# A change to a kernel

A Trainium2 kernel in raw Bass. Each change is traced through the code before it is run; then its result is given, and at the end why.

## The inputs

From the reference program:

~~~python
D_MODEL = 1024
BATCH = 1
SEQ = 256
DEPTH = 2
CHUNK = 64
Q_BLOCK = 128
PLE_DIM = 256
MLA_HEADS = 16
MLA_Q_LORA = D_MODEL // 2
MLA_KV_LORA = D_MODEL // 4
MLA_NOPE = 128
MLA_ROPE = 64
MLA_V = 128
ROPE_THETA = 10000.0
GLA_HEADS = 4
GLA_QK = D_MODEL // 2
GLA_VD = D_MODEL
GLA_DK = GLA_QK // GLA_HEADS
GLA_DV = GLA_VD // GLA_HEADS
GLA_GATE_RANK = 16
GLA_TAU = 16.0
D_FF = 2816
CONV_W = 3
N_MLA = (DEPTH + 1) // 2
N_GLA = DEPTH // 2
DN_ALPHA = (2 * DEPTH) ** 0.25
DN_BETA = (8 * DEPTH) ** -0.25
EPS = 1e-5
NEG_INF = -1e30
N_META = 16
N_A = DEPTH // 2
N_B = DEPTH - N_A
N_HEADS = 8
HEAD_DIM = D_MODEL // N_HEADS
CONV_WIDTH = 3
BLOCK = 128
PAD = (-N_META) % BLOCK
LN_EPS = 1e-5
DEEPNORM_ALPHA = (2 * DEPTH) ** 0.25
DEEPNORM_BETA = (8 * DEPTH) ** -0.25
NEG_INF_2 = -1e30
_drawn_inputs = setup_inputs
def setup_inputs(seed=0):
    out = dict(first_inputs(seed))
    for name, value in second_inputs(seed + 1).items():
        if name != "x":
            out[name + "_2"] = value
    return out
def setup_inputs(seed=0):
    import zlib
    import numpy as np
    out = dict(_drawn_inputs(seed))
    spreads = {}
    factors = {'mla_q_norm': 8.0,
     'mla_kv_norm': 8.0,
     'mla_w_uk': 2.784,
     'gla_b_a': 5.992,
     'gla_o_norm': 33.534,
     'ln1_g': 3.667,
     'ln1_b': 3.928,
     'ln2_g': 3.893,
     'ln2_b': 3.982,
     'ffn_conv_b': 8.0,
     'ple_b_gate': 54.844,
     'f_bias_2': 60.552}
    for name, (base, spread) in spreads.items():
        noise = np.random.default_rng([zlib.crc32(name.encode()), seed]).standard_normal(out[name].shape)
        drawn = base * np.exp(spread * noise) if base else spread * noise
        out[name] = __import__('jax').numpy.asarray(drawn.astype(out[name].dtype))
    for name, factor in factors.items():
        out[name] = (out[name] * factor).astype(out[name].dtype)
    return out
~~~

## The kernel

This version passes the check below. Parts that the changes do not touch are left out, as marked.

~~~python
from contextlib import ExitStack
import numpy as np
import concourse.bass as bass
from concourse import mybir
F32 = mybir.dt.float32
F32R = mybir.dt.float32r
I32 = mybir.dt.int32
ALU = mybir.AluOpType
ACT = mybir.ActivationFunctionType
AX_X = mybir.AxisListType.X
P = 128
D = 1024
KD = D // P
SEQ = 256
META = 16
T = META + SEQ
TOK = slice(META, T)
FF = 2816
NF = FF // P
UNIT = 8 * P
BANKS = 4
SLOTS = 7
AHEAD = 4
CHUNK = 64
ALPHA = 4 ** 0.25
EPS = 1e-5
NEG = -1e30
MLA_SCALE = 192 ** -0.5
ATT_SCALE = 128 ** -0.5
GLA_SCALE = 128 ** -0.5
# ... lines 31 to 40 stand in the diff
           ("kv_k", 8), ("kv_v", 8), ("kv_f", 1),
           ("up4", 44), ("down4", 22), ("att_q", 8), ("att_o", 8), ("up5", 44), ("down5", 22)]
BASE = {}
UNITS = 0
# ... lines 45 to 50 stand in the diff
    X_SPLIT[_s] = 8 * _i
H_SPLIT = {}
_c = 0
for _s, _n in (("mla", 16), ("ffn0", NF), ("gla", 8), ("ffn1", NF), ("ffn2", NF), ("conv", 8),
               ("ffn3", NF), ("ffn4", NF), ("att", 8), ("ffn5", NF)):
    H_SPLIT[_s] = _c
    _c += _n
# ... lines 58 to 64 left out
for _name, _n in VECS:
# ... lines 66 to 68 left out
CCOL = {}
NCON = 0
for _name, _n in CONSTS:
# ... lines 72 to 84 left out
    return slice(0, T) if f in (2, 3) else TOK
def build(nc, stream, xT, metaT, pT, pos, params, consts, causal, wa2, out):
    ctx = ExitStack()
    with ctx:
        def sb(name, shape, dt=F32):
            return ctx.enter_context(nc.sbuf_tensor(name, shape, dt))
        def sem(name):
            return ctx.enter_context(nc.semaphore(name))
        raw_at = -(-nc.sbuf_base // 32) * 32
        raw = sb("raw", [P, SLOTS, UNIT])
        w_hi = sb("w_hi", [P, SLOTS, UNIT], F32R)
        w_lo = nc.alloc_sbuf_tensor_at("w_lo", [P, SLOTS, UNIT], F32R, offset=raw_at)
# ... lines 97 to 101 left out
        b_hi = sb("b_hi", [P, KD, T], F32R)
        b_lo = sb("b_lo", [P, KD, T], F32R)
        mask_c = nc.alloc_sbuf_tensor_at("mask_c", [P, 8, 416], F32, offset=b_at)
        h_hi = sb("h_hi", [P, NF, T], F32R)
        h_lo = sb("h_lo", [P, NF, T], F32R)
# ... lines 107 to 117 left out
        ps = ctx.enter_context(nc.psum_tensor("ps", [P, 8, 512], F32))
# ... lines 119 to 125 left out
        ident = con[:, CCOL["ident"]:CCOL["ident"] + P]
        suffix = con[:, CCOL["suffix"]:CCOL["suffix"] + P]
        swap = con[:, CCOL["swap"]:CCOL["swap"] + P]
# ... lines 129 to 134 left out
        qn = view(work, 0, 8, SEQ)
        kn = view(work, 2048, 8, SEQ)
        vm = view(work, 4096, 2, 1024)
        qr = view(work, 6144, 4, SEQ)
# ... lines 139 to 154 left out
        qr_raw = view(yf, 0, 4, SEQ)
        qr_t = view(yf, 1024, 4, SEQ)
# ... lines 157 to 166 left out
        cosT = view(tmp, 0, SEQ)
        sinT = view(tmp, 256, SEQ)
        krm = view(tmp, 512, 2, SEQ)
        mask_m = view(tmp, 1024, 384)
        posf = view(tmp, 1408, SEQ)
        posi = view(tmp, 1664, SEQ).bitcast(I32)
        sm_m = view(tmp, 1408, 2, 384)
        pt_m = view(tmp, 2176, 2, 384)
# ... lines 175 to 195 left out
        w_lo_ready = sem("w_lo_ready")
        unit_done = sem("unit_done")
        in_x, in_meta, in_pos, in_par, in_con, in_p, in_causal, in_wa2, out_done = (
            sem(n) for n in ("in_x", "in_meta", "in_pos", "in_par", "in_con", "in_p", "in_causal", "in_wa2", "out_done"))
        zeroed = sem("zeroed")
# ... lines 201 to 203 left out
        h_hi_ready = sem("h_hi_ready")
        h_split = sem("h_split")
# ... lines 206 to 208 left out
        y_ready = sem("y_ready")
# ... lines 210 to 233 left out
        c_split = sem("c_split")
        kr_swapped = sem("kr_swapped")
        kr_ready = sem("kr_ready")
        q_copied = sem("q_copied")
        qr_copied = sem("qr_copied")
        qr_swapped = sem("qr_swapped")
        qr_ready = sem("qr_ready")
        k_copied = sem("k_copied")
        v_copied = sem("v_copied")
        scores = sem("scores")
        maxed = sem("maxed")
        exped = sem("exped")
        probs = sem("probs")
# ... lines 247 to 252 stand in the diff
        up_tap = sem("up_tap")
        h_ready = sem("h_ready")
        p_hi = sem("p_hi")
        p_split = sem("p_split")
        pp_copied = sem("pp_copied")
# ... lines 258 to 301 left out
        def each_unit(phase, body, n=None, first=0):
            n = n or dict(PHASES)[phase]
            base = BASE[phase] + first
            for i in range(n):
                body(base + i, (base + i) % BANKS, i, i // 2, i % BANKS)
        block = ctx.enter_context(nc.Block())
# ... lines 308 to 314 stand in the diff
                load(u)
            for u in range(SLOTS, UNITS):
                sp.wait_ge(unit_done, u - SLOTS + 1)
                load(u)
            for n in range(KD):
                sp.wait_ge(x_ready, 9 * (KD - 1) + n + 1)
                sp.dma_start(out[n * P:(n + 1) * P, :], x[:, n, TOK]).then_inc(out_done, 16)
            sp.wait_ge(out_done, 16 * KD)
        @block.scalar
        def _(act):
            def hi(u):
                if u < UNITS:
                    act.wait_ge(w_landed[u % SLOTS], 16 * (u // SLOTS + 1))
                    nc.scalar.activation(w_hi[:, u % SLOTS, :], raw[:, u % SLOTS, :], ACT.Copy).then_inc(w_hi_ready, 1)
            def hi_next(u):
                hi(u + AHEAD)
            steps = [0]
            def link(ins):
                steps[0] += 1
                ins.then_inc(act_step, 1)
                act.wait_ge(act_step, steps[0])
            def squares(k, tiles, cols):
                for n in tiles:
                    act.wait_ge(y_ready, KD * k + n + 1)
                    nc.scalar.activation(sq[:, n, cols], y[:, n, cols], ACT.Square).then_inc(sq_ready, 1)
            cell = [0]
            def spare(func):
                at = cell[0]
                cell[0] += 1
                nc.scalar.activation(idle[0:1, at:at + 1], ones1[0:1, 0:1], func)
            def warm(func):
                spare(func)
# ... lines 347 to 360 left out
            def exponentials(a, w0, w1, sm):
                at = 4 * (a % 2)
                act.wait_ge(maxed, a + 1)
                for b, part in ((0, slice(0, w0)), (1, slice(w0, w0 + w1))):
# ... lines 365 to 384 stand in the diff
                conv = f in CONV_FFNS
                def up(u, slot, i, j, r):
                    jb = r // 2
                    if conv:
                        act.wait_ge(unit_done, u + 1)
                        tap, done = ((f_tg, gate_tap), (f_tu, up_tap))[r % 2]
                        nc.scalar.activation(tap[:, jb, 0:n_cols], ps[:, slot, 0:n_cols], ACT.Identity,
# ... lines 392 to 398 left out
                    else:
                        hi_next(u)
                        if r % 2 == 0:
                            act.wait_ge(unit_done, u + 1)
                            nc.scalar.activation(f_act[:, jb, 0:n_cols], ps[:, slot, 0:n_cols], ACT.Silu).then_inc(gated, 1)
                    if r % 2 == 1:
                        act.wait_ge(h_ready, f * NF + j + 1)
                        nc.scalar.activation(h_hi[:, bass.ds(j, 1), cw], f_h[:, jb:jb + 1, 0:n_cols],
                                             ACT.Copy).then_inc(h_hi_ready, 1)
# ... lines 408 to 435 left out
            def embedding(l):
                warm(ACT.Sigmoid)
                u = BASE[f"gate{l}"]
                for n in range(KD):
                    slot = (u + n) % BANKS
# ... lines 441 to 453 left out
            def plain(phase, k, cw, per=1):
                early = 3 if per == 1 else 0
                for i in range(early):
                    hi_next(BASE[phase] + i)
                last = dict(PHASES)[phase] - 1
                for i in range(last + 1):
                    if early <= i < last or i == last and per > 1:
                        hi_next(BASE[phase] + i)
                    if i == last - 1 and per == 1:
                        hi_next(BASE[phase] + last)
                    if i % per == per - 1:
                        squares(k, [i // per], cw)
# ... lines 466 to 473 left out
            for n in range(KD):
                nc.scalar.activation(a_hi[:, n, TOK], x[:, n, TOK], ACT.Copy).then_inc(x_hi_ready, 1)
# ... lines 476 to 478 left out
            nc.scalar.activation(b_hi[:, :, 0:META], x[:, :, 0:META], ACT.Copy).then_inc(meta_split, 1)
            act.wait_ge(zeroed, 2)
            u = BASE["mla_in"]
            for n in range(7):
                act.wait_ge(unit_done, u + n + 1)
                if n < 6:
                    nc.scalar.activation(c_raw[:, n, :], ps[:, (u + n) % BANKS, 0:SEQ], ACT.Copy).then_inc(c_copied, 1)
                    nc.scalar.activation(c_sq[:, n, :], ps[:, (u + n) % BANKS, 0:SEQ], ACT.Square).then_inc(c_copied, 1)
                else:
                    nc.scalar.activation(kr_raw, ps[:, (u + n) % BANKS, 0:SEQ], ACT.Copy).then_inc(c_copied, 1)
                if n < 6:
                    hi_next(u + n)
                if n == 2:
                    act.wait_ge(rope_arg, 1)
                    nc.scalar.activation(sinT, sinT, ACT.Sin).then_inc(rope_tab, 1)
                    nc.scalar.activation(cosT, cosT, ACT.Sin).then_inc(rope_tab, 1)
                    warm(ACT.Sqrt)
            act.wait_ge(c_var, 2)
            nc.scalar.activation(row_c, row_c, ACT.Sqrt).then_inc(c_std, 1)
            for n in range(6):
# ... lines 499 to 533 stand in the diff
            projected(0, 0)
            layer_norm(LN["ffn0"], TOK, BASE["proj0"] + 1)
            projected(0, 1)
            embedding(0)
# ... lines 538 to 547 left out
            for m in range(2):
                nc.scalar.activation(g_k[:, m, :], ps[:, m, :], ACT.Copy).then_inc(gk_copied, 1)
# ... lines 550 to 692 left out
        def _(pool):
            steps = [0]
            def sums(k, tiles, cw):
                for n in range(1, tiles):
# ... lines 697 to 699 left out
                    for acc, src in ((acc1, y), (acc2, sq)):
                        first = src[:, 0, cw] if n == 1 else acc[:, cw]
# ... lines 702 to 718 left out
        def _(dve):
# ... lines 720 to 724 left out
            def lo_next(u):
                lo(u + AHEAD)
            steps = [0]
            def link(*ins):
                steps[0] += 1
                ins[-1].then_inc(dve_step, 1)
                dve.wait_ge(dve_step, steps[0])
# ... lines 732 to 778 left out
            def masked(t, first, w0, w1, sm, mask, mla):
                a = first + t
                at, bank = 4 * (a % 2), 4 + a % 2
                dve.wait_ge(scores, a + 1)
                held = 2 if mla else 3
                if t >= held:
                    dve.wait_ge(turned, a - held + 1)
                if mla:
                    link(nc.vector.scalar_tensor_tensor(sm[:, sm_at(a), :], ps[:, bank, 0:w0 + w1], MLA_SCALE, mask,
                                                        ALU.mult, ALU.add))
                else:
                    nc.vector.scalar_tensor_tensor(sm[:, sm_at(a), 0:w0], ps[:, bank, 0:w0],
                                                   cq_col[:, 0, t:t + 1], mask[:, t, 0:w0], ALU.add, ALU.add)
                    link(nc.vector.scalar_tensor_tensor(sm[:, sm_at(a), w0:w0 + w1], ps[:, bank, w0:w0 + w1],
                                                        cq_col[:, 1, t:t + 1], mask[:, t, w0:w0 + w1],
                                                        ALU.add, ALU.add))
# ... lines 795 to 808 stand in the diff
                link(nc.vector.reciprocal(cols[:, 8 + at:10 + at], cols[:, at + 2:at + 4]))
                nc.vector.tensor_scalar(sm[:, sm_at(a), 0:w0], sm[:, sm_at(a), 0:w0], cols[:, 8 + at:9 + at], None, ALU.mult)
                nc.vector.tensor_scalar(sm[:, sm_at(a), w0:w0 + w1], sm[:, sm_at(a), w0:w0 + w1],
                                        cols[:, 9 + at:10 + at], None, ALU.mult).then_inc(probs, 1)
            def mixed_low(a, h_count, n, bank):
                dve.wait_ge(h_hi_ready, h_count)
                nc.vector.tensor_tensor(h_lo[:, n, TOK], ps[:, bank, 0:SEQ], h_hi[:, n, TOK].bitcast(F32),
                                        ALU.subtract).then_inc(h_split, 1)
            def ffn(f):
# ... lines 818 to 821 left out
                def taps(t, jb, slot, i, dve_count):
                    w = COL["conv_w"] + 3 * f * 2 * NF
                    nc.vector.scalar_tensor_tensor(t[:, jb, 1:SEQ], ps[:, slot, 0:SEQ - 1],
                                                   par[:, bass.ds(w + 2 * NF + i, 1)], t[:, jb, 1:SEQ],
                                                   ALU.mult, ALU.add).then_inc(tapped, 1)
# ... lines 827 to 829 left out
                def up(u, slot, i, j, r):
                    jb = r // 2
                    if r % 2 == 0:
                        if conv:
                            dve.wait_ge(gate_tap, f * NF + j + 1)
                            taps(f_tg, jb, slot, i, f * 2 * NF + i + 1).then_inc(gate_conv, 1)
# ... lines 836 to 924 left out
            def plain(phase, k, cw, per=1):
                n_units = dict(PHASES)[phase]
                early = 3 if per == 1 else 0
                for i in range(early):
                    lo_next(BASE[phase] + i)
                for i in range(n_units):
                    u = BASE[phase] + i
                    if i % per == per - 1:
                        ahead = i >= 5
                        for back in reversed(range(per)):
                            if ahead:
                                lo_next(u - back)
                        dve.wait_ge(unit_done, u + 1)
                        residual(k, i // per, (u - per + 1) % BANKS, cw)
                        for back in reversed(range(per)):
                            if i - back >= early and not ahead:
                                lo_next(u - back)
# ... lines 942 to 983 left out
            nc.vector.tensor_scalar(row_c[:, 0:2], c_summed[:, 0:2], 1.0 / 512, EPS, ALU.mult, ALU.add).then_inc(c_var, 1)
            nc.vector.tensor_scalar(row_c[:, 2:4], c_summed[:, 2:4], 1.0 / 256, EPS, ALU.mult, ALU.add).then_inc(c_var, 1)
# ... lines 986 to 988 left out
            for n in range(7):
                if n < 6:
                    g = pcol("q_norm", n) if n < 4 else pcol("kv_norm", n - 4)
                    nc.vector.scalar_tensor_tensor(c_raw[:, n, :], c_raw[:, n, :], g, ps[:, 6, SEQ * (n // 4):SEQ * (n // 4 + 1)],
                                                   ALU.mult, ALU.mult).then_inc(c_normed, 1)
                if n > 0:
                    dve.wait_ge(c_hi, n)
                    nc.vector.tensor_tensor(b_lo[:, n - 1, TOK], c_raw[:, n - 1, :], b_hi[:, n - 1, TOK].bitcast(F32),
                                            ALU.subtract).then_inc(c_split, 1)
            lo_next(BASE["mla_in"] + 6)
            dve.wait_ge(kr_swapped, 1)
            dve.wait_ge(c_copied, 13)
            dve.wait_ge(c_split, 6)
            nc.vector.tensor_tensor(kr_raw, kr_raw, cosT, ALU.mult)
            link(nc.vector.tensor_tensor(qr_t[:, 0, :], ps[:, 7, 0:SEQ], sinT, ALU.mult))
# ... lines 1004 to 1029 stand in the diff
            embedding(0)
            for i in range(5):
                lo_next(BASE["gla_a"] + i)
            dve.wait_ge(ln_ready, 1)
            for m in range(2):
# ... lines 1035 to 1040 left out
            nc.vector.tensor_tensor(g_k, g_k, g_ed, ALU.mult).then_inc(kdec_ready, 1)
# ... lines 1042 to 1194 left out
        def _(pe):
            def three(dst, wh, wl, xh, xl, first, last):
                nc.tensor.matmul(dst, wh, xh, start=first, stop=False, skip_group_check=True)
                nc.tensor.matmul(dst, wh, xl, start=False, stop=False, skip_group_check=True)
                return nc.tensor.matmul(dst, wl, xh, start=False, stop=last, skip_group_check=True)
            def tile(u, t):
                return w_hi[:, u % SLOTS, t * P:(t + 1) * P], w_lo[:, u % SLOTS, t * P:(t + 1) * P]
# ... lines 1202 to 1225 left out
            def sums(k, cw, pooled):
                blocks = token_blocks(cw)
                rows = blocks[0][1]
                def column(which, src, first=False, last=False):
                    bank, base = ((6, 0), sum_place(cw))[which]
# ... lines 1231 to 1234 left out
                fresh = sum_place(cw)[0] != 6
# ... lines 1236 to 1272 left out
            def ffn(f, src_hi, src_lo, x_stage):
# ... lines 1274 to 1286 left out
                for half in range(2):
                    bank = 4 * (1 - half)
# ... lines 1289 to 1321 left out
            def project(l, i, quarters):
                u = BASE[f"proj{l}"] + i
                pe.wait_ge(w_lo_ready, u + 1)
# ... lines 1325 to 1327 left out
                for q in quarters:
                    dst = ps[:, 4 + q // 2, (q % 2) * SEQ:(q % 2 + 1) * SEQ]
                    for k in range(2):
                        ins = three(dst, *tile(u, 2 * q + k), b_hi[:, k, TOK], b_lo[:, k, TOK], k == 0, k == 1)
                if q == 3:
                    ins.then_inc(unit_done, 1)
            def wide(phase, cw, k, h_count):
                opening(phase, cw, h_hi, h_lo, h_split, h_count - KD, 4)
                for i in range(4, 8):
                    u = BASE[phase] + i
# ... lines 1338 to 1370 stand in the diff
            for at, acc in ((0, acc1), (2, acc2)):
                pe.wait_ge(c_pooled, at // 2 + 1)
                for b, (tokens, _) in enumerate(token_blocks(TOK)):
                    ins = nc.tensor.matmul(ps[:, 6, (at + b) * P:(at + b + 1) * P], acc[:, tokens:tokens + P], ones[:, :],
                                           start=True, stop=True, skip_group_check=True)
# ... lines 1376 to 1378 left out
            nc.tensor.matmul(ps[:, 7, 0:SEQ], swap, kr_raw, start=True, stop=True).then_inc(kr_swapped, 1)
            keep_busy(2)
            pe.wait_ge(c_rstd, 1)
            for j in range(4):
# ... lines 1383 to 1464 stand in the diff
            sums(LN["ffn0"], TOK, 7)
            project(0, 1, (0, 1))
            spread(LN["ffn0"], TOK, 7, row_mean, mean_ready, mean_spread)
            spread(LN["ffn0"], TOK, 6, row_var, rstd_ready, rstd_spread)
            project(0, 1, (2, 3))
            stream_product("gate0", TOK, a_hi, a_lo, "ln1")
            pe.wait_ge(pp_copied, 4)
            opening("gla_a", TOK, b_hi, b_lo, x_split, X_SPLIT["ple0"], 1)
            def by_token(phase, i, first_bank):
                u = BASE[phase] + i
                slot = u % BANKS
                pe.wait_ge(w_lo_ready, u + 1)
                for kk in range(2):
                    k = 2 * (i % 4) + kk
                    for m in range(2):
                        tokens = slice(META + m * P, META + (m + 1) * P)
# ... lines 1481 to 1616 left out
            def att_turn(t):
# ... lines 1618 to 1624 left out
                p0, p1 = sm_a[:, sm_at(a), 0:144], sm_a[:, sm_at(a), 144:416]
# ... lines 1626 to 1630 left out
            def att_mix(t):
# ... lines 1632 to 1634 left out
                nc.tensor.matmul(ps[:, 2 + a % 2, 0:SEQ], v_sh[:, 1, v], pt_a[:, a % 2, 0:SEQ], start=True, stop=False,
                                 skip_group_check=True)
                nc.tensor.matmul(ps[:, 2 + a % 2, P:SEQ], v_sh[:, 2, v], pt_a[:, a % 2, SEQ:384], start=False, stop=False,
                                 skip_group_check=True)
                nc.tensor.matmul(ps[:, 2 + a % 2, 0:SEQ], v_sh[:, 0, v], ptm_a[:, a % 2, :], start=False, stop=True,
                                 skip_group_check=True).then_inc(mixed, 1)
            def att_out(t):
# ... lines 1642 to 1645 left out
                for n in range(4):
                    at = (n % 2) * SEQ
# ... lines 1648 to 1689 left out
    for half in (slice(0, 8), slice(8, 16)):
# ... lines 1691 to 1748 left out
def _constants():
# ... lines 1750 to 1762 left out
    first = np.where(np.arange(META + P)[None, :] <= META + q, 0.0, NEG)
    second = np.where(np.arange(T)[None, :] <= META + P + q, 0.0, NEG)
# ... lines 1765 to 1791 left out
~~~

## The check

Each version is built for the chip and then run in the instruction-level simulator with its race detector on. The run must end, and the outputs must be finite and agree with the reference within bounds. A version can fail by a data race, a semaphore race, a deadlock, NaN or inf, wrong values, a read of memory that it has not written, or a refusal by the build. The simulator fills memory that was never written with NaN and refuses most reads of bytes that still belong to an earlier tile. The race detector takes semaphore waits and drains, with what follows from them, as order. Queue order serves between TensorE's matmuls and transposes, except in the row-tile case below; on another engine it does not order a compute instruction's write after an earlier compute instruction's read, whatever the distance. It also counts as data races, when nothing orders them, two engines on one PSUM bank and 32-partition quadrant, reads included; two matmuls from different row tiles of one tiling mode into one bank and quadrant; and two Pool instructions in which different Q7 cores both read or both write the same 16 partitions, the cores being counted from each operand's start partition. A wait on an engine's compute instruction covers its earlier compute instructions. Most reads of SBUF or PSUM bytes last written under another tensor's name are refused, padding included.

## Change 1, to the kernel above

~~~diff
--- before.py
+++ after.py
@@ -31,10 +31,8 @@
 GLA_TAU = 16.0
 TWO_PI = 2 * np.pi
 MAGIC = 1.5 * 2 ** 23
-PHASES = [("mla_in", 7)]
-for _half in (0, 1):
-    PHASES += [(f"mla_qn{_half}", 4), (f"mla_qr{_half}", 2), (f"mla_kn{_half}", 2), (f"mla_v{_half}", 2)]
-PHASES += [("mla_o", 16), ("up0", 44), ("down0", 22), ("proj0", 2), ("gate0", 8),
+PHASES = [("mla_in", 7), ("mla_qr", 2), ("mla_qn", 4), ("mla_kn", 2), ("mla_v", 2), ("mla_mid", 10), ("mla_oa", 8), ("mla_ob", 8)]
+PHASES += [("up0", 44), ("down0", 22), ("proj0", 2), ("gate0", 8),
            ("gla_a", 1), ("gla_k", 4), ("gla_v", 8), ("gla_q", 4), ("gla_r", 8), ("gla_o", 8),
            ("up1", 44), ("down1", 22), ("proj1", 2), ("gate1", 8),
            ("up2", 44), ("down2", 22), ("conv_in", 24), ("conv_out", 8), ("up3", 44), ("down3", 22),
@@ -45,6 +43,18 @@
 for _name, _n in PHASES:
     BASE[_name] = UNITS
     UNITS += _n
+MLA_MID = (("qr", 0), ("qr", 1), ("kn", 0), ("qn", 0), ("qn", 1), ("v", 0), ("kn", 1), ("qn", 2), ("qn", 3), ("v", 1))
+MLA_MID_BANK = ((1,), (2,), (0, 1), (2,), (0,), (1, 2), (0, 1), (2,), (3,), (0, 1))
+MLA_O_BANK = (2, 3, 0, 1)
+MLA_HALF = {"qn": 0, "qr": 4, "kn": 6, "v": 8}
+def mla_source(half, what, i):
+    return 7 + 10 * half + MLA_HALF[what] + i
+SOURCE = list(range(7))
+for _what, _n in (("qr", 2), ("qn", 4), ("kn", 2), ("v", 2)):
+    SOURCE += [mla_source(0, _what, _i) for _i in range(_n)]
+SOURCE += [mla_source(1, _what, _i) for _what, _i in MLA_MID]
+SOURCE += list(range(27, 43, 2)) + list(range(28, 43, 2))
+SOURCE += list(range(43, UNITS))
 LN = {"mla": 0, "ffn0": 1, "gla": 2, "ffn1": 3, "ffn2": 4, "conv": 5, "ffn3": 6, "ffn4": 7, "att": 8, "ffn5": 9}
 X_SPLIT = {}
 for _i, _s in enumerate(["init", "ln0", "ln1", "ple0", "ln2", "ln3", "ple1", "ln4", "ln5", "ln6", "ln7", "ln8"]):
@@ -247,6 +257,7 @@
         turned = sem("turned")
         turned_sb = sem("turned_sb")
         mixed = sem("mixed")
+        part_ready = sem("part_ready")
         gate_tap = sem("gate_tap")
         gate_conv = sem("gate_conv")
         gated = sem("gated")
@@ -308,7 +319,7 @@
         @block.sync
         def _(sp):
             def load(u):
-                sp.dma_start(raw[:, u % SLOTS, :], stream[u:u + 1, :, :].rearrange("a p n -> p (a n)")
+                sp.dma_start(raw[:, u % SLOTS, :], stream[SOURCE[u]:SOURCE[u] + 1, :, :].rearrange("a p n -> p (a n)")
                              ).then_inc(w_landed[u % SLOTS], 16)
             sp.dma_start(x[:, :, TOK], xT.rearrange("(k p) t -> p k t", p=P)).then_inc(in_x, 16)
             for u in range(SLOTS):
@@ -365,20 +376,6 @@
                     nc.scalar.activation(sm[:, sm_at(a), part], sm[:, sm_at(a), part], ACT.Exp,
                                          bias=cols[:, at + b:at + b + 1],
                                          accum_out=cols[:, at + 2 + b:at + 3 + b]).then_inc(exped, 1)
-            def attention(first, n_heads, h_base, w0, w1, sm, pt):
-                for t in range(n_heads + 2):
-                    if 2 <= t < n_heads:
-                        exponentials(first + t, w0, w1, sm)
-                    if 0 < t <= n_heads:
-                        a = first + t - 1
-                        act.wait_ge(turned, a + 1)
-                        if a - first >= 2:
-                            act.wait_ge(mixed, a - 1)
-                        nc.scalar.activation(pt[:, a % 2, :], ps[:, 6 + a % 2, 0:384], ACT.Copy).then_inc(turned_sb, 1)
-                    if t >= 2:
-                        a = first + t - 2
-                        act.wait_ge(mixed, a + 1)
-                        nc.scalar.activation(h_hi[:, h_base + t - 2, TOK], ps[:, a % 2, 0:SEQ], ACT.Copy).then_inc(h_hi_ready, 1)
             def ffn(f):
                 cw = ffn_cols(f)
                 n_cols = cw.stop - cw.start
@@ -499,35 +496,67 @@
                 act.wait_ge(c_normed, n + 1)
                 nc.scalar.activation(b_hi[:, n, TOK], c_raw[:, n, :], ACT.Copy).then_inc(c_hi, 1)
             hi_next(u + 6)
-            for half in range(2):
-                warm(ACT.Exp)
-                for phase, n, what in (("mla_qn", 4, "qn"), ("mla_qr", 2, "qr"), ("mla_kn", 2, "kn"), ("mla_v", 2, "v")):
-                    if what == "v":
-                        for t in range(2):
-                            exponentials(8 * half + t, 128, 256, sm_m)
-                    for i in range(n):
-                        u = BASE[f"{phase}{half}"] + i
-                        slot = u % BANKS
-                        act.wait_ge(unit_done, u + 1)
-                        if what == "qn":
-                            nc.scalar.activation(qn[:, 2 * i:2 * i + 2, :].rearrange("p a b -> p (a b)"), ps[:, slot, :],
-                                                 ACT.Copy).then_inc(q_copied, 1)
-                        elif what == "qr":
-                            nc.scalar.activation(qr_raw[:, 2 * i:2 * i + 2, :].rearrange("p a b -> p (a b)"),
-                                                 ps[:, slot, :], ACT.Copy).then_inc(qr_copied, 1)
-                        elif what == "kn":
-                            for b, bank in enumerate((slot, 6 + i)):
-                                nc.scalar.activation(
-                                    kn[:, 4 * i + 2 * b:4 * i + 2 * b + 2, :].rearrange("p a b -> p (a b)"),
-                                    ps[:, bank, :], ACT.Copy).then_inc(k_copied, 1)
-                        else:
-                            for m, bank in enumerate((slot, 6 + i)):
-                                nc.scalar.activation(vm[:, m, 512 * i:512 * i + 512], ps[:, bank, :],
-                                                     ACT.Copy).then_inc(v_copied, 1)
-                        hi_next(u)
-                attention(8 * half, 8, 8 * half, 128, 256, sm_m, pt_m)
+            def two_tiles(dst, i, bank):
+                return nc.scalar.activation(dst[:, 2 * i:2 * i + 2, :].rearrange("p a b -> p (a b)"), ps[:, bank, :], ACT.Copy)
+            def mla_q_rope(u, i, bank):
+                act.wait_ge(unit_done, u + 1)
+                two_tiles(qr_raw, i, bank).then_inc(qr_copied, 1)
+            def mla_query(u, i, bank):
+                act.wait_ge(unit_done, u + 1)
+                two_tiles(qn, i, bank).then_inc(q_copied, 1)
+            def mla_key(u, i, banks):
+                act.wait_ge(unit_done, u + 1)
+                for b in range(2):
+                    two_tiles(kn, 2 * i + b, banks[b]).then_inc(k_copied, 1)
+            def mla_value(u, i, banks):
+                act.wait_ge(unit_done, u + 1)
+                for m in range(2):
+                    nc.scalar.activation(vm[:, m, 512 * i:512 * i + 512], ps[:, banks[m], :], ACT.Copy).then_inc(v_copied, 1)
+            warm(ACT.Exp)
+            for i in range(2):
+                u = BASE["mla_qr"] + i
+                mla_q_rope(u, i, u % BANKS)
+                hi_next(u)
+            for i in range(4):
+                u = BASE["mla_qn"] + i
+                mla_query(u, i, u % BANKS)
+                hi_next(u)
+            for i in range(2):
+                u = BASE["mla_kn"] + i
+                mla_key(u, i, (u % BANKS, 6 + i))
+                hi_next(u)
+            u = BASE["mla_v"]
+            hi_next(u)
+            mla_value(u, 0, (u % BANKS, 6))
+            exponentials(0, 128, 256, sm_m)
+            hi_next(u + 1)
+            mla_value(u + 1, 1, ((u + 1) % BANKS, 7))
+            for i in range(18):
+                u = BASE["mla_mid"] + i
+                if i + 1 < 16:
+                    exponentials(i + 1, 128, 256, sm_m)
+                hi_next(u)
+                if i < 10:
+                    what, n = MLA_MID[i]
+                    banks = MLA_MID_BANK[i]
+                    if what == "qr":
+                        mla_q_rope(u, n, banks[0])
+                    elif what == "qn":
+                        mla_query(u, n, banks[0])
+                    elif what == "kn":
+                        mla_key(u, n, banks)
+                    else:
+                        mla_value(u, n, banks)
+                if i < 16:
+                    act.wait_ge(turned, i + 1)
+                    if i >= 2:
+                        act.wait_ge(mixed, i - 1)
+                    nc.scalar.activation(pt_m[:, i % 2, :], ps[:, 6, 0:384], ACT.Copy).then_inc(turned_sb, 1)
+                if 1 <= i <= 16:
+                    act.wait_ge(mixed, i)
+                    nc.scalar.activation(h_hi[:, i - 1, TOK], ps[:, 7, 0:SEQ], ACT.Copy).then_inc(h_hi_ready, 1)
             warm(ACT.Sqrt)
-            plain("mla_o", LN["mla"], TOK, 2)
+            plain("mla_ob", LN["mla"], TOK)
             layer_norm(LN["mla"], TOK)
             load_p(0)
             ffn(0)
@@ -795,14 +824,6 @@
                 nc.vector.tensor_reduce(cols[:, at:at + 1], sm[:, sm_at(a), 0:w0], AX_X, ALU.max, negate=True)
                 nc.vector.tensor_reduce(cols[:, at + 1:at + 2], sm[:, sm_at(a), w0:w0 + w1], AX_X, ALU.max,
                                         negate=True).then_inc(maxed, 1)
-            def attention(first, n_heads, h_base, h_tile, w0, w1, sm, mask, mla):
-                for t in range(1, n_heads + 3):
-                    if 2 <= t < n_heads:
-                        masked(t, first, w0, w1, sm, mask, mla)
-                    if 0 < t <= n_heads:
-                        normalized(first + t - 1, w0, w1, sm)
-                    if t >= 3:
-                        mixed_low(first + t - 3, h_base + t - 2, h_tile + t - 3, (first + t - 3) % 2)
             def normalized(a, w0, w1, sm):
                 at = 4 * (a % 2)
                 dve.wait_ge(exped, 2 * a + 2)
@@ -1004,26 +1025,56 @@
             dve.wait_ge(zeroed, 3)
             nc.vector.tensor_tensor(krm[0:64, 0, :], kr_raw[0:64, :], qr_t[0:64, 0, :], ALU.add).then_inc(kr_ready, 1)
             nc.vector.tensor_tensor(krm[64:P, 1, :], kr_raw[64:P, :], qr_t[64:P, 0, :], ALU.add).then_inc(kr_ready, 1)
-            for half in range(2):
-                for i in range(4):
-                    lo_next(BASE[f"mla_qn{half}"] + i)
-                for i in range(2):
-                    lo_next(BASE[f"mla_qr{half}"] + i)
-                for i in range(2):
-                    dve.wait_ge(qr_swapped, 2 * half + i + 1)
-                    for n in (2 * i, 2 * i + 1):
-                        at = (n % 2) * SEQ
-                        nc.vector.tensor_tensor(qr_t[:, n, :], ps[:, 4 + i, at:at + SEQ], sinT, ALU.mult)
-                        link(nc.vector.tensor_tensor(qr[:, n, :], qr_raw[:, n, :], cosT, ALU.mult))
-                        nc.vector.tensor_tensor(qr[:, n, :], qr[:, n, :], qr_t[:, n, :], ALU.add).then_inc(qr_ready, 1)
-                for i in range(2):
-                    lo_next(BASE[f"mla_kn{half}"] + i)
-                for t in range(2):
-                    masked(t, 8 * half, 128, 256, sm_m, mask_m, True)
-                for i in range(2):
-                    lo_next(BASE[f"mla_v{half}"] + i)
-                attention(8 * half, 8, H_SPLIT["mla"] + 8 * half, 8 * half, 128, 256, sm_m, mask_m, True)
-            plain("mla_o", LN["mla"], TOK, 2)
+            def rope(half, i, bank):
+                dve.wait_ge(qr_swapped, 2 * half + i + 1)
+                for n in (2 * i, 2 * i + 1):
+                    at = (n % 2) * SEQ
+                    nc.vector.tensor_tensor(qr_t[:, n, :], ps[:, bank, at:at + SEQ], sinT, ALU.mult)
+                    link(nc.vector.tensor_tensor(qr[:, n, :], qr_raw[:, n, :], cosT, ALU.mult))
+                    nc.vector.tensor_tensor(qr[:, n, :], qr[:, n, :], qr_t[:, n, :], ALU.add).then_inc(qr_ready, 1)
+            for i in range(2):
+                lo_next(BASE["mla_qr"] + i)
+            lo_next(BASE["mla_qn"])
+            rope(0, 0, 4)
+            lo_next(BASE["mla_qn"] + 1)
+            rope(0, 1, 5)
+            for i in range(2, 4):
+                lo_next(BASE["mla_qn"] + i)
+            for i in range(2):
+                lo_next(BASE["mla_kn"] + i)
+            lo_next(BASE["mla_v"])
+            masked(0, 0, 128, 256, sm_m, mask_m, True)
+            masked(1, 0, 128, 256, sm_m, mask_m, True)
+            normalized(0, 128, 256, sm_m)
+            lo_next(BASE["mla_v"] + 1)
+            for i in range(18):
+                if i == 2:
+                    rope(1, 0, 3)
+                if i == 6:
+                    rope(1, 1, 3)
+                if i + 1 < 16:
+                    normalized(i + 1, 128, 256, sm_m)
+                lo_next(BASE["mla_mid"] + i)
+                if i >= 10:
+                    n = i - 10
+                    dve.wait_ge(unit_done, BASE["mla_oa"] + n + 1)
+                    nc.vector.scalar_tensor_tensor(y[:, n, TOK], x[:, n, TOK], ALPHA, ps[:, MLA_O_BANK[n % 4], 0:SEQ],
+                                                   ALU.mult, ALU.add).then_inc(part_ready, 1)
+                if i + 2 < 16:
+                    masked(i + 2, 0, 128, 256, sm_m, mask_m, True)
+                if 1 <= i <= 16:
+                    mixed_low(i - 1, H_SPLIT["mla"] + i, i - 1, 7)
+            u = BASE["mla_ob"]
+            for i in range(3):
+                lo_next(u + i)
+            for i in range(8):
+                if i >= 5:
+                    lo_next(u + i)
+                dve.wait_ge(unit_done, u + i + 1)
+                dve.wait_ge(part_ready, i + 1)
+                nc.vector.tensor_tensor(y[:, i, TOK], y[:, i, TOK], ps[:, MLA_O_BANK[i % 4], 0:SEQ], ALU.add).then_inc(y_ready, 1)
+                if 3 <= i < 5:
+                    lo_next(u + i)
             layer_norm(LN["mla"], TOK, "ln0")
             ffn(0)
             layer_norm(LN["ffn0"], TOK, "ln1")
@@ -1338,33 +1389,6 @@
                     pe.wait_ge(y_ready, KD * k + i - 3)
                     whole(cw, h_hi, h_lo)(u, u % BANKS, i, i // 2, i % BANKS)
                 stats(k, cw, 6)
-            def attention(first, n_heads, h_base, scores_of, pt, p_of, value):
-                def mix(t):
-                    a = first + t
-                    pe.wait_ge(turned_sb, a + 1)
-                    if t >= 2:
-                        pe.wait_ge(h_split, h_base + t - 1)
-                    v0, v1 = value(t)
-                    nc.tensor.matmul(ps[:, a % 2, 0:SEQ], v0, pt[:, a % 2, 0:SEQ], start=True, stop=False,
-                                     skip_group_check=True)
-                    ins = nc.tensor.matmul(ps[:, a % 2, P:SEQ], v1, pt[:, a % 2, SEQ:384], start=False, stop=True,
-                                           skip_group_check=True)
-                    ins.then_inc(mixed, 1)
-                for t in range(n_heads):
-                    a = first + t
-                    if t + 2 < n_heads:
-                        pe.wait_ge(maxed, a + 1)
-                        scores_of(t + 2, 4 + a % 2).then_inc(scores, 1)
-                    pe.wait_ge(probs, a + 1)
-                    if t >= 2:
-                        pe.wait_ge(turned_sb, a - 1)
-                    p0, p1 = p_of(a)
-                    for s, src in enumerate((p0[:, 0:P], p1[:, 0:P], p1[:, P:2 * P])):
-                        ins = nc.tensor.transpose(ps[:, 6 + a % 2, s * P:(s + 1) * P], src, ident)
-                    ins.then_inc(turned, 1)
-                    if t > 0:
-                        mix(t - 1)
-                mix(n_heads - 1)
             pe.wait_ge(zeroed, 1)
             keep_busy(20)
             stream_product("mla_in", TOK, a_hi, a_lo, "init", 1)
@@ -1383,82 +1407,176 @@
                 ins = nc.tensor.transpose(ps[:, 6, j * P:(j + 1) * P], row_c[:, j:j + 1].to_broadcast([P, P]), ident)
             ins.then_inc(c_spread, 1)
             keep_busy(6)
-            for half in range(2):
-                if half:
-                    pe.wait_ge(h_split, H_SPLIT["mla"] + 8)
-                for i in range(4):
-                    u = BASE[f"mla_qn{half}"] + i
-                    pe.wait_ge(w_lo_ready, u + 1)
-                    for q in range(2):
-                        for k in range(4):
-                            if half == 0 and i == 0 and q == 0:
-                                pe.wait_ge(c_split, k + 1)
-                            ins = three(ps[:, u % BANKS, q * SEQ:(q + 1) * SEQ], *tile(u, 4 * q + k),
-                                        b_hi[:, k, TOK], b_lo[:, k, TOK], k == 0, k == 3)
-                    ins.then_inc(unit_done, 1)
-                for i in range(3):
-                    if i < 2:
-                        u = BASE[f"mla_qr{half}"] + i
-                        pe.wait_ge(w_lo_ready, u + 1)
-                        for q in range(2):
-                            for k in range(4):
-                                ins = three(ps[:, u % BANKS, q * SEQ:(q + 1) * SEQ], *tile(u, 4 * q + k),
-                                            b_hi[:, k, TOK], b_lo[:, k, TOK], k == 0, k == 3)
-                        ins.then_inc(unit_done, 1)
-                    if i > 0:
-                        pe.wait_ge(qr_copied, 2 * half + i)
-                        nc.tensor.matmul(ps[:, 3 + i, :], swap, qr_raw[:, 2 * i - 2:2 * i, :].rearrange("p a b -> p (a b)"),
-                                         start=True, stop=True).then_inc(qr_swapped, 1)
-                pe.wait_ge(kr_ready, 2)
-                pe.wait_ge(c_split, 6)
-                for i in range(2):
-                    u = BASE[f"mla_kn{half}"] + i
-                    pe.wait_ge(w_lo_ready, u + 1)
-                    for q in range(4):
-                        bank = u % BANKS if q < 2 else 6 + i
-                        for k in range(2):
-                            ins = three(ps[:, bank, (q % 2) * SEQ:(q % 2 + 1) * SEQ], *tile(u, 2 * q + k),
-                                        b_hi[:, 4 + k, TOK], b_lo[:, 4 + k, TOK], k == 0, k == 1)
-                    ins.then_inc(unit_done, 1)
-                def mla_scores(t, bank):
-                    for b, at, width in ((0, 0, P), (1, P, SEQ)):
-                        block_q = slice(b * P, (b + 1) * P)
-                        dst = ps[:, bank, at:at + width]
-                        nc.tensor.matmul(dst, qn[:, t, block_q], kn[:, t, 0:width], start=True, stop=False,
-                                         skip_group_check=True)
-                        ins = nc.tensor.matmul(dst, qr[:, t // 2, block_q], krm[:, t % 2, 0:width], start=False, stop=True,
-                                               skip_group_check=True)
-                    return ins
-                pe.wait_ge(qr_ready, 4 * half + 4)
-                pe.wait_ge(q_copied, 4 * half + 4)
-                pe.wait_ge(k_copied, 4 * half + 4)
-                for t in range(2):
-                    mla_scores(t, 4 + t).then_inc(scores, 1)
-                for i in range(2):
-                    u = BASE[f"mla_v{half}"] + i
-                    pe.wait_ge(w_lo_ready, u + 1)
-                    for m in range(2):
-                        tokens = slice(META + m * P, META + (m + 1) * P)
-                        for k in range(2):
-                            w = slice(512 * k, 512 * k + 512)
-                            ins = three(ps[:, u % BANKS if m == 0 else 6 + i, :], b_hi[:, 4 + k, tokens], b_lo[:, 4 + k, tokens],
-                                        w_hi[:, u % SLOTS, w], w_lo[:, u % SLOTS, w], k == 0, k == 1)
-                    ins.then_inc(unit_done, 1)
-                pe.wait_ge(v_copied, 4 * half + 4)
-                attention(8 * half, 8, H_SPLIT["mla"] + 8 * half, mla_scores, pt_m,
-                          lambda a: (sm_m[:, a % 2, 0:P], sm_m[:, a % 2, P:384]),
-                          lambda t: (vm[:, 0, t * P:(t + 1) * P], vm[:, 1, t * P:(t + 1) * P]))
+            def mla_query(u, bank, fresh=False):
+                pe.wait_ge(w_lo_ready, u + 1)
+                for q in range(2):
+                    for k in range(4):
+                        if fresh and q == 0:
+                            pe.wait_ge(c_split, k + 1)
+                        ins = three(ps[:, bank, q * SEQ:(q + 1) * SEQ], *tile(u, 4 * q + k),
+                                    b_hi[:, k, TOK], b_lo[:, k, TOK], k == 0, k == 3)
+                ins.then_inc(unit_done, 1)
+            def mla_swap(half, i, bank):
+                pe.wait_ge(qr_copied, 2 * half + i + 1)
+                nc.tensor.matmul(ps[:, bank, :], swap, qr_raw[:, 2 * i:2 * i + 2, :].rearrange("p a b -> p (a b)"),
+                                 start=True, stop=True).then_inc(qr_swapped, 1)
+            def mla_key(u, banks):
+                pe.wait_ge(w_lo_ready, u + 1)
+                for q in range(4):
+                    for k in range(2):
+                        ins = three(ps[:, banks[q // 2], (q % 2) * SEQ:(q % 2 + 1) * SEQ], *tile(u, 2 * q + k),
+                                    b_hi[:, 4 + k, TOK], b_lo[:, 4 + k, TOK], k == 0, k == 1)
+                ins.then_inc(unit_done, 1)
+            def mla_value(u, banks):
+                pe.wait_ge(w_lo_ready, u + 1)
+                for m in range(2):
+                    tokens = slice(META + m * P, META + (m + 1) * P)
+                    for k in range(2):
+                        w = slice(512 * k, 512 * k + 512)
+                        ins = three(ps[:, banks[m], :], b_hi[:, 4 + k, tokens], b_lo[:, 4 + k, tokens],
+                                    w_hi[:, u % SLOTS, w], w_lo[:, u % SLOTS, w], k == 0, k == 1)
+                ins.then_inc(unit_done, 1)
+            def mla_scores(t):
+                if t >= 2:
+                    pe.wait_ge(maxed, t - 1)
+                slot = t % 8
+                for b, at, width in ((0, 0, P), (1, P, SEQ)):
+                    block_q = slice(b * P, (b + 1) * P)
+                    dst = ps[:, 4 + t % 2, at:at + width]
+                    nc.tensor.matmul(dst, qn[:, slot, block_q], kn[:, slot, 0:width], start=True, stop=False,
+                                     skip_group_check=True)
+                    ins = nc.tensor.matmul(dst, qr[:, slot // 2, block_q], krm[:, t % 2, 0:width], start=False, stop=True,
+                                           skip_group_check=True)
+                ins.then_inc(scores, 1)
+            def mla_turn(t):
+                pe.wait_ge(probs, t + 1)
+                if t > 0:
+                    pe.wait_ge(turned_sb, t)
+                else:
+                    pe.wait_ge(v_copied, 4)
+                p0, p1 = sm_m[:, t % 2, 0:P], sm_m[:, t % 2, P:384]
+                for j, part in enumerate((p0[:, 0:P], p1[:, 0:P], p1[:, P:2 * P])):
+                    ins = nc.tensor.transpose(ps[:, 6, j * P:(j + 1) * P], part, ident)
+                ins.then_inc(turned, 1)
+            def mla_mix(t):
+                pe.wait_ge(turned_sb, t + 1)
+                if t > 0:
+                    pe.wait_ge(h_split, H_SPLIT["mla"] + t)
+                v = slice((t % 8) * P, (t % 8 + 1) * P)
+                nc.tensor.matmul(ps[:, 7, 0:SEQ], vm[:, 0, v], pt_m[:, t % 2, 0:SEQ], start=True, stop=False,
+                                 skip_group_check=True)
+                nc.tensor.matmul(ps[:, 7, P:SEQ], vm[:, 1, v], pt_m[:, t % 2, SEQ:384], start=False, stop=True,
+                                 skip_group_check=True).then_inc(mixed, 1)
+            def mla_out(u, part, bank):
+                pe.wait_ge(w_lo_ready, u + 1)
+                for k in range(KD):
+                    ins = three(ps[:, bank, 0:SEQ], *tile(u, k), h_hi[:, KD * part + k, TOK], h_lo[:, KD * part + k, TOK],
+                                k == 0, k == KD - 1)
+                ins.then_inc(unit_done, 1)
+            u = BASE["mla_qr"]
+            mla_query(u, u % BANKS, True)
+            mla_query(u + 1, (u + 1) % BANKS)
+            u = BASE["mla_qn"]
+            mla_query(u, u % BANKS)
+            mla_swap(0, 0, 4)
+            mla_query(u + 1, (u + 1) % BANKS)
+            mla_swap(0, 1, 5)
+            mla_query(u + 2, (u + 2) % BANKS)
+            mla_query(u + 3, (u + 3) % BANKS)
+            pe.wait_ge(kr_ready, 2)
+            pe.wait_ge(c_split, 6)
+            u = BASE["mla_kn"]
+            mla_key(u, (u % BANKS, 6))
+            mla_key(u + 1, ((u + 1) % BANKS, 7))
+            u = BASE["mla_v"]
+            pe.wait_ge(k_copied, 2)
+            mla_value(u, (u % BANKS, 6))
+            pe.wait_ge(qr_ready, 4)
+            pe.wait_ge(q_copied, 4)
+            pe.wait_ge(k_copied, 4)
+            mla_scores(0)
+            mla_scores(1)
+            mla_value(u + 1, ((u + 1) % BANKS, 7))
+            for i in range(18):
+                u = BASE["mla_mid"] + i
+                if i + 2 == 8:
+                    pe.wait_ge(qr_ready, 6)
+                    pe.wait_ge(q_copied, 5)
+                    pe.wait_ge(k_copied, 6)
+                if i + 2 == 10:
+                    pe.wait_ge(q_copied, 6)
+                if i + 2 == 12:
+                    pe.wait_ge(qr_ready, 8)
+                    pe.wait_ge(q_copied, 7)
+                    pe.wait_ge(k_copied, 8)
+                if i + 2 == 14:
+                    pe.wait_ge(q_copied, 8)
+                if i + 2 < 16:
+                    mla_scores(i + 2)
+                if i == 0:
+                    mla_query(u, 1)
+                elif i == 1:
+                    mla_query(u, 2)
+                    pe.wait_ge(v_copied, 1)
+                    mla_swap(1, 0, 3)
+                elif i == 2:
+                    pe.wait_ge(v_copied, 3)
+                    pe.wait_ge(qr_copied, 3)
+                    mla_key(u, (0, 1))
+                elif i == 3:
+                    pe.wait_ge(qr_copied, 4)
+                    mla_query(u, 2)
+                elif i == 4:
+                    pe.wait_ge(k_copied, 5)
+                    mla_query(u, 0)
+                elif i == 5:
+                    pe.wait_ge(k_copied, 6)
+                    pe.wait_ge(q_copied, 5)
+                    mla_value(u, (1, 2))
+                    pe.wait_ge(qr_ready, 6)
+                    mla_swap(1, 1, 3)
+                elif i == 6:
+                    pe.wait_ge(q_copied, 6)
+                    pe.wait_ge(v_copied, 5)
+                    mla_key(u, (0, 1))
+                elif i == 7:
+                    pe.wait_ge(v_copied, 6)
+                    mla_query(u, 2)
+                elif i == 8:
+                    pe.wait_ge(qr_ready, 8)
+                    mla_query(u, 3)
+                elif i == 9:
+                    pe.wait_ge(k_copied, 8)
+                    mla_value(u, (0, 1))
+                else:
+                    n = i - 10
+                    if n == 0:
+                        pe.wait_ge(h_split, H_SPLIT["mla"] + 8)
+                        pe.wait_ge(q_copied, 7)
+                    elif n == 1:
+                        pe.wait_ge(q_copied, 8)
+                    elif n == 2:
+                        pe.wait_ge(v_copied, 7)
+                    elif n == 3:
+                        pe.wait_ge(v_copied, 8)
+                    else:
+                        pe.wait_ge(part_ready, n - 3)
+                    mla_out(u, 0, MLA_O_BANK[n % 4])
+                if i < 16:
+                    mla_turn(i)
+                if i == 9:
+                    pe.wait_ge(v_copied, 6)
+                if i == 13:
+                    pe.wait_ge(v_copied, 8)
+                if 1 <= i <= 16:
+                    mla_mix(i - 1)
             pe.wait_ge(h_split, H_SPLIT["ffn0"])
-            def mla_o(u, slot, i, j, r):
-                second = r % 2
-                pe.wait_ge(w_lo_ready, u + 1)
-                if second == 0 and j >= 2:
-                    pe.wait_ge(y_ready, KD * LN["mla"] + j - 1)
-                for k in range(8):
-                    ins = three(ps[:, (slot - second) % BANKS, 0:SEQ], *tile(u, k), h_hi[:, 8 * second + k, TOK],
-                                h_lo[:, 8 * second + k, TOK], second == 0 and k == 0, second == 1 and k == 7)
-                ins.then_inc(unit_done, 1)
-            each_unit("mla_o", mla_o)
+            for n in range(8):
+                if n < 4:
+                    pe.wait_ge(part_ready, n + 5)
+                else:
+                    pe.wait_ge(y_ready, KD * LN["mla"] + n - 3)
+                mla_out(BASE["mla_ob"] + n, 1, MLA_O_BANK[n % 4])
             stats(LN["mla"], TOK, 6)
             ffn(0, a_hi, a_lo, "ln0")
             project(0, 0, (0, 1, 2, 3))
~~~

### Trace

1. Hunks in order.
 - PHASES: MLA becomes mla_in 7, qr 2, qn 4, kn 2, v 2, mid 10, oa 8, ob 8.
 - SOURCE: permutes the stream rows that `load` fetches.
 - New semaphore `part_ready`.
 - ScalarE: `attention` removed; MLA body rewritten with an 18-trip loop, PSUM banks 0-3, 6, 7.
 - VectorE: `attention` removed; `rope`, the 18-trip loop and a two-part residual into `y` added.
 - TensorE: `attention` and `mla_o` removed; new query, key, value, score, turn, mix and out pieces.

2. Units and SOURCE. The old order was 7 + 2·10 + 16 = 43; the new one is 7+2+4+2+2+10+8+8 = 43. BASE: qr 7, qn 9, kn 13, v 15, mid 17, oa 27, ob 35, up0 43. Old half 0 has qn at 7, qr 11, kn 13, v 15, and `mla_source` gives 7+0, 7+4, 7+6, 7+8. Half 1 starts at 17. Old mla_o alternated halves per n: 27, 29, … first; 28, 30, … second. All match. `BASE["mla_mid"]+i` for i = 10..17 is 27..34, which is oa.

3. Is each unit's hi and lo issued once, in order? On ScalarE, mla_in issues hi for u+n+4, n = 0..5, then u+6. The new phases cover 7..16, the loop 17..34, and `plain("mla_ob")` with per=1 covers 35..42. VectorE: qr 2, qn 1+1+2, kn 2, v 1+1, loop 18, then ob 3 + (i=3,4) + (i=5,6,7) = 8. The counts close.

4. Can the AHEAD of 4 deadlock? Slots are 7, so load(u) needs unit_done ≥ u−6. At loop trip i ScalarE issues hi(21+i), which needs that raw slot loaded: unit_done ≥ 15+i, so unit 14+i complete. That is three trips back. Unit order on TensorE equals the trip order, so unit_done counts are exact.

5. Opening part. qr units 7, 8 go to banks 3, 0; qn 9..12 to 1, 2, 3, 0; kn 13, 14 to (1,6), (2,7); v 15, 16 to (3,6), (0,7). Is bank 3 free for unit 7? Units 3 (bank 3) and 4 (bank 0) of mla_in are copied by ScalarE. `pe.wait_ge(c_split, k + 1)` follows c_normed, which follows ScalarE's copies. Unit 9 on bank 1: unit 5 was copied likewise. Unit 10 on bank 2 held unit 6, kr_raw's copy; TensorE's swap reads kr_raw earlier.

6. Unit 11 reuses bank 3, last read by the qr_copied 1 copy: `mla_swap(0, 0, 4)` waited qr_copied ≥ 1. Unit 12 on bank 0: `mla_swap(0,1,5)` waited for 2. Unit 13 on bank 1, read by q_copied 1 for unit 9, with no q_copied wait. Does another wait cover it? `mla_key` waits w_lo_ready ≥ 14. lo(13) comes from lo_next(9) on VectorE, and lo requires the w_hi conversion of unit 13. ScalarE issues hi(13) by hi_next(9), after the copy of unit 9. A wait on an engine's compute instruction covers its earlier compute instructions, so the bank 1 read is complete. Unit 14: hi_next(10) follows copy 10, same cover. Unit 15 on bank 3: hi_next(11) follows copy 11. Unit 16 on bank 0: hi_next(12) follows copy 12.

7. Bank 6 for unit 13: earlier c_spread data read by VectorE's c_normed scaling; c_split 6 comes later on VectorE. Bank 7 for unit 14 held the swapped kr; kr_ready 2 follows its read. Unit 15 on bank 6 waits k_copied 2. Unit 16 on bank 7 comes after k_copied 4. Banks 4, 5: scores 0, 1 after qr_ready 4, which follows the rope reads.

8. Does ScalarE's order `hi_next(15); mla_value(15); exponentials(0); hi_next(16); mla_value(16)` block? exponentials(0) needs masked(0), which needs scores; TensorE issues scores before unit 16, needing only k_copied 4 and qr_ready 4. VectorE reaches masked after lo_next(15), i.e. lo(19), whose hi(19) is issued before mla_value(15). normalized(0) needs exped 2, then lo_next(16) needs hi(20), issued after exponentials(0). No cycle. lo(16) came from lo_next(12), earlier.

9. `masked`: "if t >= held: wait turned ≥ a-held+1", with t up to 15 and first 0, so masked(2) waits turned 1. At trip i VectorE does normalized(i+1), lo, masked(i+2), mixed_low(i−1). TensorE at trip i: scores(i+2) waits maxed ≥ i+1, the unit, turn(i), mix(i−1). ScalarE trip i: exponentials(i+1), hi, evacuation, turned_sb, then mixed(i) copy.
 scores(i+2) goes into bank 4+i%2, whose scores(i) was masked; maxed i+1 follows. exponentials(i+1) needs maxed i+2, from masked(i+1), issued at VectorE trip i−1. normalized(i+1) needs it; masked(i+2) needs turned i+1, from TensorE trip i. mixed_low(i−1) needs h_hi i.

10. Cycle check at TensorE waits in the unit slot. Trip 1: v_copied 1, then `mla_swap(1,0,3)` waits qr_copied 3, ScalarE trip 0. VectorE rope(1,0) at trip 2 waits qr_swapped 3. Trip 2 waits qr_copied 3, k units. Trip 3: qr_copied 4 from ScalarE trip 1. Trip 5: `qr_ready 6` from VectorE trip 2. Trip 6 scores(8): qr_ready 6, q_copied 5 (unit 20 of trip 3), k_copied 6 (trip 2). Trip 6 VectorE rope(1,1) needs qr_swapped 4, issued in TensorE trip 5. Trip 8: qr_ready 8. Trip 8 scores(10): q_copied 6. Trip 10: q_copied 7 (trip 7), k_copied 8 (trip 6). Trip 12: q_copied 8 (trip 8). All earlier trips.

11. Overwrites of qn, kn, vm, qr by half 1 while half 0 is still in use.
 - qr_raw i=0 at ScalarE trip 0: swap and VectorE's rope(0) read it; ScalarE's maxed 1 wait covers rope on VectorE.
 - kn slots 0-3 are written at trip 2: scores 0-3 must be complete. ScalarE waited unit_done 20, and unit 19 follows scores(4) on TensorE.
 - qn 0,1 at trip 3, unit after scores(5). qn 2,3 at trip 4 after scores(6).
 - v 0 at trip 5 writes vm columns 0-511, heads 0-3: unit 22 comes after mix(3) in trip 4. Closed.
 - kn 4-7 at trip 6: unit after scores(8), slot 0; scores 4-7 done.
 - qn 4,5 at trip 7: after scores(7).
 - v 1 at trip 9: heads 4-7, unit 26 after mix(7) in trip 8.
 - qr slots 0,1 are rewritten at VectorE trip 2 by rope(1,0), serving heads 0-3. VectorE before it has waited scores 4 in masked(3) at trip 1, and scores(3) precedes. Slots 2,3, heads 4-7, at trip 6: masked(7) at trip 5 waited scores 8. qr_t is VectorE-only: the product then `link` on the following instruction covers it; the next n writes a different slot.

12. Use of half-1 values: mix(8) in trip 9 needs heads 0-3; `i == 9: v_copied 6`. mix(12) in trip 13: v_copied 8. Good.

13. Banks in the loop. Trip 0 bank 1: last read by k_copied 1. Trip 1 bank 2: k_copied 3; both covered by k_copied 4. Swap bank 3: v_copied 1 is ScalarE's read of unit 15. Trip 2 banks 0, 1: bank 0 by v_copied 3; bank 1 by qr_copied 3. Trip 3 bank 2 by qr_copied 4. Trip 4 bank 0 by k_copied 5. Trip 5 bank 1 k_copied 6, bank 2 q_copied 5; bank 3 by qr_ready 6. Trip 6 bank 0 q_copied 6, bank 1 v_copied 5. Trip 7 bank 2 v_copied 6. Trip 8 bank 3 qr_ready 8. Trip 9 (0,1) k_copied 8. oa: bank 2 q_copied 7, 3 q_copied 8, 0 v_copied 7, 1 v_copied 8. At n ≥ 4, part_ready n−3.

14. Bank 6 in turn: turned_sb t covers ScalarE's read; at t=0 v_copied 4 covers both unit 15 and 16 copies. Bank 7 in mix(0): same. mix(t) waits h_split ≥ t, i.e. mixed_low(t−1) complete, after ScalarE's h_hi copy. But the three engines on bank 7: VectorE waits h_hi. pt_m reuse waits mixed i−1.

15. Deadlock around that: mix(i−1) in TensorE trip i needs h_split i−1, from VectorE trip i−1's mixed_low(i−2), which needs ScalarE's h_hi at trip i−1, needing mixed i−1 from TensorE trip i−1. Fine. At trip 0 ScalarE's turned 1 needs v unit copies it already made. VectorE's oa residual at trip i needs unit_done of TensorE trip i's unit, before turn(i); scores precede. TensorE trip 10 h_split +8 comes from VectorE trip 8. part_ready 1 from trip 10 serves trip 14.
 lo at VectorE trip i needs hi(21+i), issued by ScalarE after exponentials(i+1), whose masked is earlier. Unit 17+i on TensorE needs lo of trip i−4.

16. `y` in oa: is `y` aliased with yf (`qr_raw = view(yf, …)`, width 1024, `qr_t` at 1024..2047)? Residual writes y at trips 10-17; qr_raw's last readers are swap(1,1) (TensorE trip 5) and VectorE rope. unit_done 28 covers the swap. qr_raw's ScalarE writes precede qr_copied and hence that too. But "A read of bytes last written under another tensor's name": both views name their own base; y's write precedes its read. The old residual also wrote y only after attention; c_raw views may share yf, and are consumed in the opening.

17. ob: trips 0-3 banks 2, 3, 0, 1 wait part_ready 5..8, reads of the oa units n+4. Later ones wait y_ready n−3. The `tensor_tensor` reads y (SBUF) and one PSUM bank: legal. `dve.wait_ge(part_ready, i + 1)` orders y's rewrite. ScalarE squares wait y_ready n+1. y_ready counts 8, matching KD·0. `plain("mla_ob")` on ScalarE only issues hi and squares.

18. ob's h_split: `H_SPLIT["ffn0"]` = 16; mixed_low at i = 16 delivers it. stats at bank 6: turn(15) was read by ScalarE before h_hi 16. TensorE waited h_split 16. The Pool `sums` waits on y_ready, unprinted but unchanged. The sm_m aliasing posi and pt_m regions are unchanged.

19. First-needed tables: sm_m rewrite masked(i+2) after turned i+1 closes; cols slot reuse: masked(i+2) writes cols of a%2 after exponentials(i), through exped. ScalarE's exp writing accum after normalized's reads: maxed comes later on VectorE. Riskiest is bank 1 for unit 13, closed by `pe.wait_ge(w_lo_ready, u + 1)` through hi_next(9). No fault is found; the forecast is a pass, the remaining risk lying in left-out aliasing lines.

Verdict before the run: it passes the check (chance of passing: 80 in 100).

### Result

The version failed with a data race.

~~~text
RaceCondition: Single-core race (core 0)
WRITE(y) without proper synchronization with prior op READ(y) which is DVE instruction #59, but this WRITE is only synchronized with DVE instructions through #58.
Prior Instruction I-4383 : DVE TensorTensor wait:S[zeroed]>=3 out=[dt.float32@tmp_set+512:[[3072, 64], [1, 256]]] in=[dt.float32@y_set+1536:[[2176, 64], [1, 256]], dt.float32@y_set+1024:[[2176, 64], [1, 256]]] op=AluOpType.add  update:S[kr_ready]++1
Current Instruction I-4392 : DVE TensorTensor wait:S[qr_swapped]>=1 out=[dt.float32@y_set+1024:[[2176, 128], [1, 256]]] in=[dt.float32@ps_set+2048:[[4096, 128], [1, 256]], dt.float32@tmp_set+256:[[3072, 128], [1, 256]]] op=AluOpType.mult 
~~~

## Trying a fix

The prior read, DVE #59, is the first `kr_ready` add: its output at `tmp_set+512` is `krm`, its inputs are `kr_raw` at `y_set+1536` and `qr_t[:, 0, :]` at `y_set+1024`. The current write is `rope(0, 0, 4)`'s first product into `qr_t[:, 0, :]`, ordered only through #58. The old swap followed units 7 to 12; its `w_lo_ready` wait for 13 covered `lo(12)`, issued after both adds. Now `mla_swap(0, 0, 4)` follows unit 9, whose `lo(9)` came from `lo_next(5)`, before them. Moving the swap set it off. VectorE must wait for both adds before `rope`. `kr_ready` at 2 does that directly, and also protects `kr_raw`, which is `qr_t` slot 2 (1024 + 2·256), from `rope(0, 1, 5)`. The second half is ordered by TensorE's `qr_ready` 4 wait.

~~~diff
--- before.py
+++ after.py
@@ -1036,4 +1036,5 @@
                 lo_next(BASE["mla_qr"] + i)
             lo_next(BASE["mla_qn"])
+            dve.wait_ge(kr_ready, 2)
             rope(0, 0, 4)
             lo_next(BASE["mla_qn"] + 1)
~~~

The wait on `kr_ready` 2 completes both adds before any `rope` product, so slots 0 and 2 of `qr_t` are free. Both increments come earlier on VectorE, and no later one is printed, so the wait can neither block nor miscount. The other reuses of `qr_t`, `qr` and `qr_raw` were recounted and have waits. A race hidden behind this one, in the 18-trip loop or in left-out aliasing, is the remaining risk. Chance of passing: 82 in 100.

The patched version passed the check.

The run confirms the cause: the one added wait is enough, and the check found no second fault behind the first. The patched version was not run on a chip. The patch removes the reported race by ordering both adds before `rope`, and keeps the whole change. If queue order already keeps these accesses apart on a chip, the wait only meets the check's rule. Moving TensorE's `pe.wait_ge(kr_ready, 2)` ahead of `mla_swap(0, 0, 4)` would also order them, untested here.

## Why change 1 failed

The check's rule decides: outside TensorE, queue order does not order a compute instruction's write after an earlier compute instruction's read. Before the change, `qr_swapped` carried that order back to VectorE, as a side effect of a later unit's `w_lo_ready` wait. The body of `lo` and the call `lo_next(5)` stand in left-out lines; that `lo` raises `w_lo_ready` on VectorE is inferred from the printed waits and calls.

On a chip probably only the checker objects (not run): the Trainium skill's PSUM page calls the VectorE queue strict FIFO, and the three `lo_next` calls stand between.

The trace in hindsight. Step 11 went wrong: "qr_t is VectorE-only: the product then `link` on the following instruction covers it; the next n writes a different slot." It looked only inside `rope` and took one engine as sufficient. The opening's other readers of slot 0, the two `krm` adds, were never matched with rope's first write.

The printed code showed it. The only printed wait on `kr_ready`, TensorE's `pe.wait_ge(kr_ready, 2)`, stands after `mla_swap(0, 1, 5)`. Step 6 used cover through lo numbers for bank 1, but the same count was not made for the moved swap.

Step 7 noted `kr_ready` 2 only for bank 7. Step 19's "No fault is found" falls with step 11. Step 8's "needing only" leaves out the printed wait on `q_copied` 4; ScalarE raises that count before `k_copied` 4, so the step's conclusion stands.

To carry over. When a change moves an instruction whose semaphore another engine waits on, list the waits that its engine has passed by then, and see which orders were carried only by waits that now come later. Outside TensorE, the check asks for such an order, by a wait or a drain, for a compute instruction's write after an earlier compute instruction's read even when both are on one engine.
